# A change to a kernel

A Trainium2 kernel in Tile for eight cores. Each change is traced through the code before it is run; then its result is given, and at the end why.

## The inputs

From the reference program:

~~~python
D_MODEL = 1024
BATCH = 1
SEQ = 1024
DEPTH = 2
GRID_W = 64
CTX_LEN = 256
N_MIXERS = 2
HEAD_DIM = 64
NORM_EPS = 1e-6
ATTN_SCALE = HEAD_DIM ** -0.5
A_HEADS = 16
A_KV_HEADS = 4
A_GROUP = A_HEADS // A_KV_HEADS
A_WIDTH = A_HEADS * HEAD_DIM
A_KV_WIDTH = A_KV_HEADS * HEAD_DIM
A_IN = 2 * A_WIDTH + 2 * A_KV_WIDTH
ROPE_THETA = 10000.0
ROPE_AXIS_DIM = HEAD_DIM // 2
ROPE_HALF = ROPE_AXIS_DIM // 2
Q_BLOCK = 128
B_HEADS = 16
B_WIDTH = B_HEADS * HEAD_DIM
B_IN = 4 * B_WIDTH
WIN_R = 8
WIN_C = 16
N_A_LAYERS = (DEPTH + N_MIXERS - 1) // N_MIXERS
N_B_LAYERS = DEPTH // N_MIXERS
kernel_name = "hybrid_gqa_natten_prefix_dit"
_drawn_inputs = setup_float32
def setup_float32(seed: int = 0) -> dict:
    key = jax.random.key(0)
    ks = jax.random.split(key, 20)
    f32 = jnp.float32
    d = D_MODEL
    nrm = lambda k, shp, s: (jax.random.normal(k, shp, f32) * s)
    return {
        "x": nrm(ks[0], (BATCH, SEQ, d), 1.0),
        "c": nrm(ks[1], (BATCH, d), 1.0),
        "ctx": nrm(ks[2], (BATCH, CTX_LEN, d), 1.0),
        "c_ctx": nrm(ks[3], (d,), 1.0),
        "norm_g": 1.0 + nrm(ks[4], (DEPTH, d), 0.02),
        "w_mod": nrm(ks[5], (DEPTH, d, 3 * d), 0.5 * d ** -0.5),
        "b_mod": nrm(ks[6], (DEPTH, 3 * d), 0.01),
        "a_w_in": nrm(ks[7], (N_A_LAYERS, d, A_IN), d ** -0.5),
        "a_q_norm_g": 1.0 + nrm(ks[8], (N_A_LAYERS, HEAD_DIM), 0.02),
        "a_k_norm_g": 1.0 + nrm(ks[9], (N_A_LAYERS, HEAD_DIM), 0.02),
        "a_w_out": nrm(ks[10], (N_A_LAYERS, A_WIDTH, d), A_WIDTH ** -0.5),
        "b_w_in": nrm(ks[11], (N_B_LAYERS, d, B_IN), d ** -0.5),
        "b_rpb": nrm(ks[12], (N_B_LAYERS, B_HEADS, 2 * WIN_R - 1, 2 * WIN_C - 1), 0.02),
        "b_w_out": nrm(ks[13], (N_B_LAYERS, B_WIDTH, d), B_WIDTH ** -0.5),
        "final_norm_g": 1.0 + nrm(ks[14], (d,), 0.02),
    }
def setup_float32(seed=0):
    import zlib
    import numpy as np
    out = dict(_drawn_inputs(seed))
    spreads = {}
    factors = {'ctx': 3.171,
     'norm_g': 8.0,
     'b_mod': 8.0,
     'a_q_norm_g': 8.0,
     'a_k_norm_g': 8.0,
     'b_rpb': 59.029,
     'final_norm_g': 8.337}
    for name, (base, spread) in spreads.items():
        noise = np.random.default_rng([zlib.crc32(name.encode()), seed]).standard_normal(out[name].shape)
        drawn = base * np.exp(spread * noise) if base else spread * noise
        out[name] = __import__('jax').numpy.asarray(drawn.astype(out[name].dtype))
    for name, factor in factors.items():
        out[name] = (out[name] * factor).astype(out[name].dtype)
    return out
def setup_inputs():
    return {k: jnp.asarray(v).astype(jnp.bfloat16) for k, v in setup_float32(0).items()}
~~~

## The kernel

This version passes the check below. Parts that the changes do not touch are left out, as marked.

~~~python
import numpy as np
import ml_dtypes
from concourse import bass, mybir
F32 = mybir.dt.float32
F32R = mybir.dt.float32r
F16 = mybir.dt.float16
BF = mybir.dt.bfloat16
ACT = mybir.ActivationFunctionType
ALU = mybir.AluOpType
AX = mybir.AxisListType
G8 = [list(range(8))]
NEG = -30000.0
# ... lines 13 to 21 left out
def _tables():
    p = np.arange(128)
    d = p % 64
    axis, half, i = d // 32, (d % 32) // 16, d % 16
    inv = (10000.0 ** (-np.arange(0, 32, 2, dtype=np.float32) / 32)).astype(np.float32)
    tok = np.arange(1024)
    pos = np.stack([tok // 64, tok % 64]).astype(np.float32)
    ang = pos[axis] * inv[i][:, None]
    cos, sin = np.cos(ang), np.sin(ang) * np.where(half == 0, -1.0, 1.0)[:, None]
    tab = np.zeros((8, 128, 2, 160), np.float32)
    for r in range(8):
        tab[r, :, 0, :128] = cos[:, 128 * r:128 * r + 128]
        tab[r, :, 0, 128:] = 1.0
        tab[r, :, 1, :128] = sin[:, 128 * r:128 * r + 128]
    ident = np.eye(128, dtype=np.float32)
    block = (p[:, None] // 64 == p[None, :] // 64).astype(np.float32)
    cf = np.concatenate([ident, block], 1)
    c = np.arange(64)
    c0 = np.clip(c - 8, 0, 48)
    ok = (c[None] >= c0[:, None]) & (c[None] < c0[:, None] + 16)
    ms = np.where(ok, 0.0, NEG)
    mt = ms.T
    ch = np.zeros((128, 832), np.float32)
    ch[:, 0:128] = ident
    ch[:, 128:192] = 1.0
# ... lines 47 to 59 stand in the diff
        for dr in range(15):
            cb[h * 15 + dr, 128 + h * 15 + dr] = 1.0
            cb[h * 15 + dr, 160 + h * 15 + 14 - dr] = 1.0
    return tab, cf, ch.astype(np.float16), cb.astype(ml_dtypes.bfloat16)
LO = [0, 0, 0, 2, 4, 6, 8, 8]
NR = [8, 8, 9, 9, 9, 9, 8, 8]
UL = [(0, 4), (0, 4), (0, 5), (1, 6), (2, 7), (3, 8), (4, 8), (4, 8)]
def kernel(tc, ins, outs):
    nc = tc.nc
    out = outs[0]
    V, S, P, T = nc.vector, nc.scalar, nc.gpsimd, nc.tensor
    tab_np, cf_np, ch_np, cb_np = _tables()
    tab_d = nc.inline_tensor(tab_np, name="tabd")
    cf_d = nc.inline_tensor(cf_np, name="cfd")
    ch_d = nc.inline_tensor(ch_np, name="chd")
    cb_d = nc.inline_tensor(cb_np, name="cbd")
    pid = nc.sync.partition_id()
    with tc.sbuf_pool(name="w", bufs=1) as wp, tc.sbuf_pool(name="k", bufs=1) as kp, \
            tc.sbuf_pool(name="t", bufs=2) as tp, \
            tc.psum_pool(name="pa", bufs=2) as pa, tc.psum_pool(name="pb", bufs=4) as pb:
        def bank(shape, dt=F32, name="bk"):
            return pb.tile(shape, dt, name=name, tag="bk")
        def big(shape, dt=F32, name="bg"):
            return pa.tile(shape, dt, name=name, tag="bg")
        S.preload_act_table_set("natural_log_exp_and_others")
        dma = nc.sync.dma_start
        def after(d, ref):
            tc.add_manual_dep(d.ins, ref.ins.name, mybir.DependencyInfo(
                mybir.DependencyClass.Sync, mybir.DependencyReason.DATA), reason="queue order")
        xci = kp.tile([128, 2, 1024], BF, name="xci", tag="VC")
        xin, cin = xci[:, 0], xci[0:32, 1]
        vec = kp.tile([16, 128], BF, name="vec")
        vec2 = kp.tile([32, 128], BF, name="vec2")
        cb = kp.tile([128, 192], BF, name="cb")
        cf = kp.tile([128, 256], F32, name="cf")
        ch = kp.tile([128, 832], F16, name="ch")
        tab = kp.tile([128, 2, 160], F32, name="tab")
        wm = [wp.tile([128, 8, 384], BF, name="wm0", tag="wm")]
        wa = wp.tile([128, 8, 2560], BF, name="wa", tag="wa")
        wao = wp.tile([128, 8, 1024], BF, name="wao", tag="wao")
        gfb = wp.tile([128, 1024], BF, name="gfb")
        rp = kp.tile([30, 31], BF, name="rp")
        V.memset(vec2[:], 0.0)
        wmv = ins["w_mod"].rearrange("l (k p) c -> l p k c", p=128)
        wav = ins["a_w_in"][0].rearrange("(k p) c -> p k c", p=128)
        wbv = ins["b_w_in"][0].rearrange("(k p) c -> p k c", p=128)
        dma(out=cb[:], in_=cb_d[:, :])
        dma(out=vec[0:8, :], in_=ins["c"][0].rearrange("(a b) -> a b", b=128))
        dma(out=vec[8:16, :], in_=ins["c_ctx"][:].rearrange("(a b) -> a b", b=128))
        dma(out=cin, in_=ins["ctx"][0])
        dma(out=xin, in_=ins["x"][0])
        dma(out=wm[0][:], in_=wmv[0])
        dma(out=vec2[0:16, :], in_=ins["norm_g"][:, :].rearrange("l (a b) -> (l a) b", b=128))
        dma(out=vec2[16:22, :], in_=ins["b_mod"][:, :].rearrange("l (a b) -> (l a) b", b=128))
# ... lines 114 to 116 left out
        dma(out=rp[:], in_=ins["b_rpb"][0].rearrange("h a b -> (h a) b"))
        dma(out=ch[:], in_=ch_d[:, :])
        dma(out=cf[:], in_=cf_d[:, :])
        dma(out=wa[:, :, 1024:1280], in_=wav[:, :, 1024:1280])
        idb, idf, idh = cb[:, 0:128], cf[:, 0:128], ch[:, 0:128]
# ... lines 122 to 128 left out
        epsc = kp.tile([128, 1], F32, name="epsc")
# ... lines 130 to 162 left out
        def modsend(cc, recv, loc, al):
            return cc.remote_dma_broadcast_einops(
                al[:].rearrange("p r s v -> p r (s v)"), loc[:].rearrange("p s v -> p (s v)"),
                remote_sem=recv, repeat="R p f -> S p R f")
        def modfin(l, al):
# ... lines 168 to 172 left out
            for v in range(2):
                ref = V.scalar_tensor_tensor(a[:, v], m[:, 8:16, v], 1.0, gn, ALU.add, ALU.mult)
# ... lines 175 to 177 left out
        xT = kp.tile([128, 8, 160], F32, name="xT", tag="xT")
# ... lines 179 to 190 left out
        def ssq_mm(ps, sq, k0, n):
            for k in range(k0, k0 + n):
                T.matmul(ps[:], onr[:], sq[:, k, :], start=(k == 0), stop=(k == 7))
        def rstd_from(ps, name):
            lnv = tp.tile([128, 160], F32, name="lnv", tag="lnv")
            rb = kp.tile([128, 160], F32, name=name)
            S.activation(lnv[:], ps[:], ACT.Ln, scale=1.0 / 1024, bias=epsc[:])
            S.activation(rb[:], lnv[:], ACT.Exp, scale=-0.5)
            return rb
# ... lines 200 to 211 left out
        with tc.collective(replica_groups=G8, shared_outs=[al0[:]], sems=1) as cc:
            (recv,) = cc.sems
            inc = modsend(cc, recv, loc0, al0)
            cc.wait_inc(recv, inc, acquire=[al0[:]])
# ... lines 216 to 221 left out
        KAB = kp.tile([128, 9216], F16, name="KAB", tag="KAB")
        KA = KAB[:, 0:5120].rearrange("p (r g t) -> p r g t", r=8, g=4)
        KB = KAB[:, 5120:9216].rearrange("p (r g t) -> p r g t", r=8, g=4)
        KC = kp.tile([128, 4, 256], F16, name="KC", tag="KC")
        QB = kp.tile([128, 8, 2, 160], F16, name="QB", tag="QB")
        KBC = kp.tile([128, 4, 256], F16, name="KBC")
        for t_, v_ in ((QB, 0.0), (KBC, 1.0), (KB, 1.0)):
            P.memset(t_[64:128], v_)
        wm.append(wp.tile([128, 8, 384], BF, name="wm1", tag="wm"))
# ... lines 231 to 237 left out
        hhi = kp.tile([128, 8, 160], F16, name="hhi", tag="hhi")
        hlo = kp.tile([128, 8, 160], F16, name="hlo", tag="hlo")
# ... lines 240 to 242 left out
        for k in range(8):
            S.activation(h32[:, k, 0:128], h32[:, k, 0:128], ACT.Identity, scale=a0[:, 0, k:k + 1],
                         bias=sh0[:, 0, k:k + 1])
# ... lines 246 to 258 left out
        def qk_proj(cols, n, pool=bank):
            ps = pool([128, n, 160], name="qps")
            for k in range(8):
                for m in range(n):
                    w_ = wa[:, k, cols + 128 * m:cols + 128 * m + 128]
                    T.matmul(ps[:, m, :], w_, hhi[:, k], start=(k == 0 and m == 0), stop=False,
                             skip_group_check=True)
                    T.matmul(ps[:, m, :], w_, hlo[:, k], start=False, stop=(k == 7), skip_group_check=True)
            return ps
        class Tail:
            def __init__(self, ps, n, u):
                self.ps, self.n, self.u = ps, n, u
                self.qg = tp.tile([128, n, 160], F32, name="qg", tag="qg")
                self.rot = tp.tile([128, n, 160], F32, name="rot", tag="rot")
# ... lines 273 to 309 left out
        VA = kp.tile([128, 8, 256], F16, name="VA", tag="VA")
        VC = kp.tile([32, 8, 256], F16, name="VC", tag="VC")
# ... lines 312 to 319 left out
        QA = kp.tile([128, 8, 2, 160], F16, name="QA", tag="QA")
        def q_out(qg, m0, n):
            ms = slice(m0, m0 + n)
# ... lines 323 to 332 left out
        zo = kp.tile([128, 8, 160], F16, name="zo", tag="zo")
        m16 = kp.tile([128, 16], F16, name="m16")
        mc16 = kp.tile([128, 4], F16, name="mc16")
        mx = kp.tile([128, 16, 3], F32, name="mx")
# ... lines 337 to 357 left out
        def mrow(g):
            pr = bank([128, 512], name="mrow")
# ... lines 360 to 368 left out
        def vx(g, kc, par):
            t_ = VXa[kc // 4][:, kc % 4] if kc < 8 else VX2[:, kc - 8]
            return t_[:, 128 * g + 64 * (1 - par):128 * g + 64 * (1 - par) + 128]
        def gated(g, o_, n_, sl_):
            rl = tp.tile([128, 2, n_], F32, name="rl", tag=f"rl{n_}")
# ... lines 374 to 382 left out
        pts, ols, cqs = {}, {}, {}
        def st_(g, c2):
            qa, qb = qab(g)
            st = big([128, 2, 4, 128], name="st")
            for u in range(2):
                kc = 2 * c2 + u
                T.matmul(st[:, u], kx(KA, KC, g, kc), qa[:, :, 0:128], start=True, stop=False)
                T.matmul(st[:, u], kx(KB, KBC, g, kc), qb[:, :, 0:128], start=False, stop=True)
            pt = tp.tile([128, 2, 2, 2, 128], F16, name="pt", tag="pt")
            S.activation(pt[:].rearrange("p u a b t -> p (u a b t)"), st[:].rearrange("p u a t -> p (u a t)"),
                         ACT.Exp)
            pts[g, c2] = pt
        def pv_(g, c2):
            if c2 == 0:
                ols[g] = bank([128, 2, 2, 128], name="ol")
            for u in range(2):
                kc = 2 * c2 + u
                for par in range(2):
                    T.matmul(ols[g][:, par], vx(g, kc, par), pts[g, c2][:, u, :, par, :],
                             start=(kc == 0 and par == 0), stop=(kc == 9), skip_group_check=True)
        def cst_(g):
            qa, qb = qab(g)
            cq = bank([128, 384], name="cq") if g < 3 else big([128, 384], name="cq")
            stc = cq[:, 0:256].rearrange("p (u a t) -> p u a t", u=2, a=4)
            for u in range(2):
                T.matmul(stc[:, u], kx(KA, KC, g, 8 + u), qa[:, :, 128:160], start=True, stop=False)
                T.matmul(stc[:, u], kx(KB, KBC, g, 8 + u), qb[:, :, 128:160], start=False, stop=True)
            ptc = tp.tile([128, 2, 2, 2, 32], F16, name="ptc", tag="ptc")
            S.activation(ptc[:].rearrange("p u a b t -> p (u a b t)"), cq[:, 0:256], ACT.Exp)
            cqs[g] = (cq, ptc)
        def cpv_(g):
            cq, ptc = cqs[g]
            olc = cq[:, 256:384].rearrange("p (q a t) -> p q a t", q=2, a=2)
            for u in range(2):
                for par in range(2):
                    T.matmul(olc[:, par], vx(g, 8 + u, par), ptc[:, u, :, par, :], start=(u == 0 and par == 0),
                             stop=(u == 1), skip_group_check=True)
        def fin_(g):
            gated(g, ols[g], 128, slice(0, 128))
            gated(g, cqs[g][0][:, 256:384].rearrange("p (q a t) -> p q a t", q=2, a=2), 32, slice(128, 160))
        raw = [kp.tile([128, 64, 30], F16, name=f"raw{d}", tag=f"raw{d}") for d in range(2)]
        rpf = kp.tile([31, 2, 32], F16, name="rpf")
        def bias_raw0():
            rps = bank([31, 2, 32], name="rpps")
            for d in range(2):
                T.matmul(rps[:, d, :], rp[:], cb[0:30, 128 + 32 * d:160 + 32 * d], start=True, stop=True)
# ... lines 429 to 441 stand in the diff
            BTi = kp.tile([128, 2, 10, 64], F16, name="BTi")
            BSe = kp.tile([128, 2, 14, 64], F16, name="BSe")
            BSi = kp.tile([128, 2, 832], F16, name="BSi")
            for d, Be in ((0, BTe), (1, BSe)):
                for h in range(2):
                    for rho in range(2):
                        pr = slice(64 * rho, 64 * rho + 64)
                        st = h * 15 + 1 - rho
                        P.tensor_add(Be[pr, h], raw[d][pr, :, st:st + 14].rearrange("p c f -> p f c"),
                                     ch[pr, 192 + 64 * d:256 + 64 * d].unsqueeze(1).broadcast_to([64, 14, 64]))
            P.tensor_copy(BTi[:], BTe[:, :, 2:12])
            P.memset(BTi[:, :, 0], NEG)
            P.memset(BTi[64:128, :, 1], NEG)
            P.memset(BTi[0:64, :, 9], NEG)
            P.memset(BSi[:, :, 576:832], 0.0)
            BSv = BSi[:, :, 0:576].rearrange("p h (e c) -> p h e c", c=64)
            P.tensor_copy(BSv, BSe[:, :, 2:11])
            P.memset(BSv[0:64, :, 8], NEG)
            P.memset(BSv[64:128, :, 0], NEG)
            return BTe, BTi, BSe, BSi
        sz = kp.tile([128, 8, 160], F16, name="sz", tag="sz")
        def silu_from(dst, ps, n):
            zc = kp.tile([128, n], F32, name="zc", tag="zc")
            ze = tp.tile([128, n], F32, name="ze", tag="ze")
            S.activation(zc[:], ps, ACT.Relu, bias=c44[:])
            S.activation(ze[:], zc[:], ACT.Exp, scale=-1.0, bias=c44[:])
            S.activation(ze[:], ze[:], ACT.Ln, bias=1.0)
            S.activation(ze[:], ze[:], ACT.Exp, scale=-1.0)
            return lambda: V.tensor_mul(dst, ze[:], ps)
        def z_(b):
            n = (3, 3, 2)[b]
            ps = bank([128, n, 160], name="zps")
            for m in range(n):
                for k in range(8):
                    c_ = 1536 + 128 * (3 * b + m)
                    T.matmul(ps[:, m, :], wa[:, k, c_:c_ + 128], hhi[:, k], start=(k == 0), stop=(k == 7))
            return silu_from(sz[:, 3 * b:3 * b + n].rearrange("p a b -> p (a b)"), ps[:].rearrange("p a b -> p (a b)"), n * 160)
        ENG = mybir.EngineType
        with tc.manual_schedule(engines={ENG.PE, ENG.Activation, ENG.DVE, ENG.Pool}):
            for t_ in (VXa[0], VXa[1], VX2):
                P.memset(ones_of(t_), 1.0)
                P.memset(t_[:, :, 512:576], 1.0)
            with tc.collective(replica_groups=G8, shared_outs=[KAB[:, 0:5120], VA[:], VC[:], al1[:]], sems=1) as cc:
                (recv,) = cc.sems
                inc = cc.remote_dma_broadcast_einops(
                    KA.rearrange("p r g t -> p r (g t)"), ks[:].rearrange("p m a t -> p (m a t)"),
                    remote_sem=recv, repeat="R p f -> S p R f")
                inc += cc.remote_dma_broadcast_einops(VA[:], vsb[:], remote_sem=recv, repeat="R p f -> S p R f")
                inc += cc.remote_dma_broadcast_einops(VC[:], vcs[:], remote_sem=recv, repeat="R p f -> S p R f")
# ... lines 491 to 501 left out
                cc.wait_inc(recv, inc, acquire=[KAB[:, 0:5120], VA[:], VC[:], al1[:]])
# ... lines 503 to 507 left out
            for d in (
                    dma(out=wao[:], in_=ins["a_w_out"][0].rearrange("(k p) c -> p k c", p=128)),
                    dma(out=gfb[:], in_=ins["final_norm_g"][:].rearrange("(o c) -> o c", o=1).broadcast_to([128, 1024]))):
                after(d, kref)
            wbA = wp.tile([128, 8, 2560], BF, name="wbA", tag="wa")
            wbB = wp.tile([128, 8, 512], BF, name="wbB", tag="wm")
            for a, c_ in enumerate((1024, 1536, 0, 512, 2048)):
                after(dma(out=wbA[:, :, 512 * a:512 * a + 512], in_=wbv[:, :, c_:c_ + 512]), kref)
            after(dma(out=wbB[:], in_=wbv[:, :, 2560:3072]), kref)
# ... lines 517 to 519 left out
            for r in range(4):
                P.tensor_copy(KB[0:64, r], KA[64:128, r, :, 0:128])
            max_j(0, 1)
            qps.append(qk_proj(768, 2, big))
            tl[1].b()
            q_out(tl[1].qg, 2, 2)
# ... lines 526 to 528 left out
            zm = z_(0)
            max_j(0, 3)
            for r in range(4, 8):
                P.tensor_copy(KB[0:64, r], KA[64:128, r, :, 0:128])
            P.tensor_copy(KBC[0:64], KC[64:128])
            P.tensor_copy(v_of(VX2), VC2[:].rearrange("p c (g d) -> p c g d", g=4))
            mrow(0)
            zm()
            for i in range(2):
                V.tensor_copy(v_of(VXa[i]), VA[:, 4 * i:4 * i + 4].rearrange("p c (g d) -> p c g d", g=4))
            tl[2].b()
            zm = z_(1)
            st_(0, 0)
            max_j(1, 0)
            zm()
            for g in range(4):
                for c2 in range(5):
                    s_ = 5 * g + c2
                    if c2 < 4:
                        st_(g, c2 + 1)
                    else:
                        cst_(g)
                        if g < 3:
                            st_(g + 1, 0)
                    if g < 3 and c2 < 3:
# ... lines 554 to 561 stand in the diff
                    if s_ == 0:
                        tl[3] = Tail(qps[3], 2, 0)
                        tl[3].a()
                        q_out(tl[2].qg, 4, 2)
                        tl[3].b()
                    if s_ == 1:
                        zm = z_(2)
                    if s_ == 2:
                        zm()
                        q_out(tl[3].qg, 6, 2)
                        bias_raw0()
                        a1, sh1, gt1, _ = modfin(1, al1)
                    if 3 <= s_ < 11:
                        bias_raw(s_ - 3)
                    if s_ == 11:
                        BTe, BTi, BSe, BSi = bias_tables()
# ... lines 578 to 583 stand in the diff
                            for k in ks_:
                                for m in range((3, 3, 2)[b]):
                                    mm = 3 * b + m
                                    T.matmul(y3[b][:, m], wao[:, k, 128 * mm:128 * mm + 128], zo[:, k],
                                             start=(k == 0 and m == 0), stop=(k == 7), skip_group_check=True)
                    if s_ == 6:
                        shx = kp.tile([128, 8, 160], F16, name="shx", tag="hlo")
                        P.tensor_copy(shx[:, :, 0:128], sh1[:, 0].unsqueeze(2).broadcast_to([128, 8, 128]))
                        P.tensor_copy(shx[:, :, 128:160], sh1[:, 1].unsqueeze(2).broadcast_to([128, 8, 32]))
                        gb = kp.tile([128, 1024], F16, name="gb", tag="VC")
                        dg = kp.tile([128, 8, 128], F16, name="dg", tag="zc")
                        on16 = kp.tile([128, 128], F16, name="on16")
                        V.memset(on16[:], 1.0)
                        V.tensor_mul(dg[:], idh.unsqueeze(1).broadcast_to([128, 8, 128]),
                                     gt1[:, 0].unsqueeze(2).broadcast_to([128, 8, 128]))
                    if s_ in (11, 12):
                        a = s_ - 11
                        ps = bank([128, 512], name="gps")
# ... lines 602 to 612 stand in the diff
                V.tensor_copy(xa[:, :, 160 + v:161 + v], sh1[:, v].unsqueeze(2))
            for b, n in enumerate((3, 3, 2)):
                ms = slice(3 * b, 3 * b + n)
                for m in range(n):
                    mm = 3 * b + m
                    V.scalar_tensor_tensor(x1[:, mm, 0:128], y3[b][:, m, 0:128], gt0[:, 0, mm:mm + 1],
                                           xT[:, mm, 0:128], ALU.mult, ALU.add)
                    S.activation(xa[:, mm, 0:128], x1[:, mm, 0:128], ACT.Copy, scale=a1[:, 0, mm:mm + 1])
                cs = x1[:, ms, 128:160]
                V.tensor_mul(cs, y3[b][:, :, 128:160], gt0[:, 1, ms].unsqueeze(2).broadcast_to([128, n, 32]))
                V.tensor_add(cs, cs, xT[:, ms, 128:160])
                P.tensor_mul(xa[:, ms, 128:160], cs, a1[:, 1, ms].unsqueeze(2).broadcast_to([128, n, 32]))
                if b < 2:
# ... lines 626 to 813 stand in the diff
~~~

## The check

Each version is built for the chip and then run in the instruction-level simulator with its race detector on. The run must end, and the outputs must be finite and agree with the reference within bounds. A version can fail by a data race, a semaphore race, a deadlock, NaN or inf, wrong values, a read of memory that it has not written, or a refusal by the build. The simulator fills memory that was never written with NaN and refuses most reads of bytes that still belong to an earlier tile. Tile gives a tile its slot at its first write; tiles of one tag take their slots in the order in which the code first writes them, while other ready work may be reordered; a deadlock over slots is found when the kernel is built.

## Change 1, to the kernel above

~~~diff
--- before.py
+++ after.py
@@ -47,13 +47,9 @@
     ch[:, 192:256] = np.concatenate([mt, mt])
     ch[:, 256:320] = np.concatenate([ms, ms])
     j = np.arange(31)[:, None]
-    y = np.arange(128)[None]
-    bt = (y - 48 == j).astype(np.float32)
-    bs = (78 - y == j).astype(np.float32)
-    ch[0:31, 320:448] = bt
-    ch[0:31, 448:576] = bt
-    ch[0:31, 576:704] = bs
-    ch[0:31, 704:832] = bs
+    y = np.arange(256)[None]
+    ch[0:31, 320:576] = (y - 48 - j) % 64 == 0
+    ch[0:31, 576:832] = (78 - y - j) % 64 == 0
     cb = np.zeros((128, 192), np.float32)
     cb[:, 0:128] = ident
     for h in range(2):
@@ -429,13 +425,12 @@
             V.tensor_copy(rpf[:], rps[:])
         def bias_raw(i):
             d, q4 = i // 4, i % 4
-            bnd = ch[0:31, 320 + 256 * d:576 + 256 * d].rearrange("p (a y) -> p a y", a=2)
+            b0 = 320 + 256 * d
             ps = bank([128, 16, 30], name="bps")
             for c in range(16):
                 cc_ = q4 * 16 + c
-                for rho in range(2):
-                    T.matmul(ps[64 * rho:64 * rho + 64, c, :], bnd[:, rho, 63 - cc_:127 - cc_],
-                             rpf[:, 1 - d, 0:30], start=True, stop=True)
+                T.matmul(ps[:, c, :], ch[0:31, b0 + 63 - cc_:b0 + 191 - cc_], rpf[:, 1 - d, 0:30],
+                         start=True, stop=True)
             S.copy(raw[d][:, 16 * q4:16 * q4 + 16], ps[:])
         def bias_tables():
             BTe = kp.tile([128, 2, 14, 64], F16, name="BTe")
@@ -554,8 +549,8 @@
                         max_j(g + 1, c2 + 1)
                     elif g < 2 and c2 == 4:
                         max_j(g + 2, 0)
-                    elif g == 3 and c2 in (1, 2, 3):
-                        yproj(c2 - 1, range(6))
+                    elif g == 3 and c2 == 2:
+                        yproj(0, range(6))
                     if g < 3 and c2 == 3:
                         mrow(g + 1)
                     pv_(g, c2)
@@ -578,6 +573,9 @@
                     if c2 == 4:
                         cpv_(g)
                         fin_(g)
+                        if g == 3:
+                            yproj(1, range(6))
+                            yproj(2, range(6))
                     if g == 3 and c2 == 0:
                         y3 = [bank([128, n, 160], name="yps") for n in (3, 3, 2)]
                         def yproj(b, ks_):
@@ -602,11 +600,14 @@
                         T.matmul(ps[:], on16[:], dg[:, 4 * a:4 * a + 4].rearrange("p a b -> p (a b)"),
                                  start=True, stop=True)
                         S.copy(gb[:, 512 * a:512 * a + 512], ps[:])
-            wbo = kp.tile([128, 8, 1024], BF, name="wbo", tag="KAB")
-            dma(out=wbo[:], in_=ins["b_w_out"][0].rearrange("(k p) c -> p k c", p=128))
+            wbZ = kp.tile([128, 8, 1024], BF, name="wbZ", tag="KAB")
+            for a in range(2):
+                dma(out=wbZ[:, :, 512 * a:512 * a + 512], in_=wbv[:, :, 3072 + 512 * a:3584 + 512 * a])
             x1 = kp.tile([128, 8, 160], F32, name="x1")
             xa = tp.tile([128, 8, 162], F16, name="xa", tag="x5")
             sq1 = tp.tile([128, 8, 160], F32R, name="sq1", tag="x5")
+            QT = kp.tile([128, 2, 1024], F16, name="QT", tag="VA")
+            P.memset(QT[64:128], 0.0)
             for b in range(3):
                 yproj(b, (6, 7))
             for v in range(2):
@@ -626,188 +627,236 @@
                     P.tensor_mul(sq1[:, ms], x1[:, ms], x1[:, ms])
                 else:
                     S.activation(sq1[:, ms], x1[:, ms], ACT.Square)
-            wbZ = wp.tile([128, 8, 1024], BF, name="wbZ", tag="wao")
-            dma(out=wbZ[:], in_=wbv[:, :, 3072:4096])
-        KT = kp.tile([128, 2, 1280], F16, name="KT", tag="xT")
-        QT = kp.tile([128, 2, 1024], F16, name="QT", tag="VA")
-        V1 = tp.tile([128, 10, 192], F16, name="V1", tag="x5")
-        for t_, v_ in ((KT, 1.0), (QT, 0.0)):
-            P.memset(t_[64:128], v_)
-        snd = kp.tile([128, 2, 8, 160], F16, name="snd", tag="QA")
-        rcv = kp.tile([128, 2, 8, 160], F16, name="rcv", tag="QB")
-        ks1, qs1, kr, qr = snd[:, 0], snd[:, 1], rcv[:, 0], rcv[:, 1]
-        vs1 = kp.tile([128, 8, 160], F16, name="vs1", tag="sz")[:]
-        vr = kp.tile([128, 8, 160], F16, name="vr", tag="hlo")[:]
-        zs1 = kp.tile([128, 8, 128], F16, name="zs1", tag="KC")[:]
-        sz1 = kp.tile([128, 8, 128], F16, name="sz1", tag="zo")[:]
-        def proj(w_of, n_tok, emit):
-            for m0, n in ((0, 3), (3, 3), (6, 2)):
-                ps = bank([128, n, n_tok], name="p1")
-                for m in range(n):
-                    for k in range(8):
-                        T.matmul(ps[:, m], w_of(m0 + m, k), h1[:, k, 0:n_tok], start=(k == 0), stop=(k == 7))
-                emit(m0, n, ps)
-        def a2a(dst, src):
-            with tc.collective(replica_groups=G8, shared_outs=[dst], sems=1) as cc:
+            KT = kp.tile([128, 2, 1280], F16, name="KT", tag="xT")
+            P.memset(KT[64:128], 1.0)
+            snd = kp.tile([128, 2, 8, 160], F16, name="snd", tag="QA")
+            rcv = kp.tile([128, 2, 8, 160], F16, name="rcv", tag="QB")
+            ks1, qs1, kr, qr = snd[:, 0], snd[:, 1], rcv[:, 0], rcv[:, 1]
+            vs1 = kp.tile([128, 8, 160], F16, name="vs1", tag="sz")[:]
+            vr = kp.tile([128, 8, 160], F16, name="vr", tag="raw0")[:]
+            zs1 = kp.tile([128, 8, 128], F16, name="zs1", tag="KC")[:]
+            sz1 = kp.tile([128, 8, 128], F16, name="sz1", tag="zo")[:]
+            h1 = kp.tile([128, 8, 160], F16, name="h1")
+            ogt = kp.tile([128, 2, 8, 128], F16, name="ogt", tag="raw1")
+            og, oT = ogt[:, 0], ogt[:, 1]
+            m1 = kp.tile([128, 8, 2], F16, name="m1")
+            junk = kp.tile([128, 512], F16, name="junk", tag="hhi")
+            MB = ((0, 3), (3, 3), (6, 2))
+            def wA(base):
+                return lambda m, k: wbA[:, k, base + 128 * m:base + 128 * m + 128]
+            def wV(m, k):
+                return wA(2048)(m, k) if m < 4 else wbB[:, k, 128 * m - 512:128 * m - 384]
+            def proj(pool, w_of, src, nt, b):
+                m0, n = MB[b]
+                ps = pool([128, n, nt], name="p1")
+                for k in range(8):
+                    for m in range(n):
+                        T.matmul(ps[:, m], w_of(m0 + m, k), src[:, k, 0:nt], start=(k == 0 and m == 0),
+                                 stop=(k == 7), skip_group_check=True)
+                return ps
+            def bc(n, w):
+                return rb1[:, 0:w].unsqueeze(1).broadcast_to([128, n, w])
+            pk = [proj(big, wA(0), xa, 162, 0), proj(big, wA(0), xa, 162, 1)]
+            rps1 = bank([128, 160], name="rps1")
+            ssq_mm(rps1, sq1, 0, 8)
+            pk.append(proj(bank, wA(0), xa, 162, 2))
+            rb1 = rstd_from(rps1, "rb1")
+            for b in range(3):
+                m0, n = MB[b]
+                ms = slice(m0, m0 + n)
+                tk = tp.tile([128, n, 160], F32, name="tk", tag="qg")
+                V.tensor_mul(tk[:], pk[b][:, :, 0:160], bc(n, 160))
+                V.tensor_add(ks1[:, ms, 0:128], tk[:, :, 0:128], pk[b][:, :, 160:161].broadcast_to([128, n, 128]))
+                V.tensor_add(ks1[:, ms, 128:160], tk[:, :, 128:160],
+                             pk[b][:, :, 161:162].broadcast_to([128, n, 32]))
+            pq = [proj(pool, wA(1024), xa, 162, b) for b, pool in enumerate((bank, bank, big))]
+            for k in range(0, 8, 2):
+                th = tp.tile([128, 2, 160], F32, name="th", tag="rot")
+                V.tensor_mul(th[:], xa[:, k:k + 2, 0:160], bc(2, 160))
+                V.tensor_add(h1[:, k:k + 2], th[:], shx[:, k:k + 2])
+            for b in range(3):
+                m0, n = MB[b]
+                tk = tp.tile([128, n, 128], F32, name="tk", tag="qg")
+                V.scalar_tensor_tensor(tk[:], pq[b][:, :, 0:128], 0.125, bc(n, 128), ALU.mult, ALU.mult)
+                V.scalar_tensor_tensor(qs1[:, m0:m0 + n, 0:128], pq[b][:, :, 160:161].broadcast_to([128, n, 128]),
+                                       0.125, tk[:], ALU.mult, ALU.add)
+            V1 = tp.tile([128, 10, 192], F16, name="V1", tag="x5")
+            s1, s2, s3 = {}, {}, {}
+            def mx_mm(t):
+                c0 = LO[t] // 2
+                s1[t] = [bank([128, 512], name="s1") for _ in range(2)]
+                for h in range(2):
+                    r_ = slice(64 * h, 64 * h + 64)
+                    T.matmul(s1[t][h][:], qr[r_, t, 0:128], kr[r_, c0:c0 + 4, 0:128], start=True, stop=True)
+                s2[t] = bank([128, 2, 256], name="s2")
+                for h in range(2):
+                    r_ = slice(64 * h, 64 * h + 64)
+                    T.matmul(s2[t][:, h], qr[r_, t, 0:128], kr[r_, :, 128:160], start=True, stop=True)
+            def mr_mm(t, tx):
+                s3[tx] = ps = bank([128, 384], name="s3")
+                if tx < 8 and 2 <= tx <= 5:
+                    c0 = LO[tx] // 2
+                    for h in range(2):
+                        r_ = slice(64 * h, 64 * h + 64)
+                        T.matmul(ps[:, 256 + 64 * h:320 + 64 * h], qr[r_, tx, 0:128], kr[r_, c0 + 4, 0:64],
+                                 start=True, stop=True)
+                if t >= 0:
+                    for h in range(2):
+                        T.matmul(ps[64:65, 128 * h:128 * h + 128], m1[:, t, h:h + 1], idh, start=True, stop=True)
+                    S.activation(QT[64:65, :, 128 * t:128 * t + 128],
+                                 ps[64:65, 0:256].rearrange("o (h t) -> o h t", h=2), ACT.Copy, scale=-1.0)
+            def mx_red(t):
+                inter = 2 <= t <= 5
+                mx = tp.tile([128, 2, 3], F32, name="mx1", tag="mx1")
+                w_ = 3 if inter else 2
+                if inter:
+                    for h in range(2):
+                        V.tensor_tensor_reduce(junk[:, 0:64], s3[t][:, 256 + 64 * h:320 + 64 * h],
+                                               BSi[:, h, 512:576], 1.0, -3e38, ALU.add, ALU.max, mx[:, h, 2:3])
+                for h in range(2):
+                    if inter:
+                        b1 = BSi[:, h, 0:512]
+                    else:
+                        e0 = LO[t] - 2 * t + 7 - 1
+                        b1 = BSe[:, h, e0:e0 + 8].rearrange("p e c -> p (e c)")
+                    V.tensor_tensor_reduce(junk[:], s1[t][h][:], b1, 1.0, -3e38, ALU.add, ALU.max, mx[:, h, 0:1])
+                V.reduce_max(mx[:, :, 1], s2[t][:], axis=AX.X)
+                V.reduce_max(m1[:, t], mx[:, :, 0:w_], axis=AX.X)
+            pts1, olp = {}, {}
+            def st1_(t):
+                inter = 2 <= t <= 5
+                u0, u1 = UL[t]
+                nu = u1 - u0
+                nb = nu + 2
+                for h in range(2):
+                    st = big([128, nb, 128], name="st1")
+                    q = QT[:, h, 128 * t:128 * t + 128]
+                    for i in range(nb):
+                        kcol = 128 * (u0 + i) if i < nu else 1024 + 128 * (i - nu)
+                        T.matmul(st[:, i], KT[:, h, kcol:kcol + 128], q, start=True, stop=(i >= nu))
+                        if i < nu:
+                            f0 = 2 * t - 2 * (u0 + i)
+                            b_ = BTi[:, h, f0 + 4:f0 + 6] if inter else BTe[:, h, f0 + 6:f0 + 8]
+                            T.matmul(st[:, i], idh, b_.rearrange("p f c -> p (f c)"), start=False, stop=True)
+                    pt = tp.tile([128, 7, 128], F16, name=f"pt1{h}", tag=("pt", "pt1")[h])
+                    S.activation(pt[:, 0:nb], st[:], ACT.Exp)
+                    pts1[t, h] = pt
+            def pv1_(t):
+                u0, u1 = UL[t]
+                nu = u1 - u0
+                nb = nu + 2
+                if t % 2 == 0:
+                    olp[t // 2] = bank([128, 2, 2, 128], name="ol1")
+                ol = olp[t // 2][:, t % 2]
+                for i in range(nb):
+                    vi = u0 + i if i < nu else 8 + i - nu
+                    for h in range(2):
+                        T.matmul(ol[:, h], V1[:, vi, 64 * h:64 * h + 128], pts1[t, h][:, i],
+                                 start=(i == 0 and h == 0 and t % 2 == 0), stop=(i == nb - 1), skip_group_check=True)
+            def gate1_(p):
+                ol = olp[p]
+                rl = tp.tile([128, 2, 128], F32, name="rl1", tag="rl128")
+                S.activation(rl[0:64], ol[64:128, :, 0], ACT.Ln)
+                S.activation(rl[64:128], ol[0:64, :, 1], ACT.Ln)
+                S.activation(rl[:], rl[:], ACT.Exp, scale=-1.0)
+                V.tensor_mul(rl[:], rl[:], sz1[:, 2 * p:2 * p + 2])
+                for h in range(2):
+                    r_ = slice(64 * h, 64 * h + 64)
+                    V.tensor_mul(og[r_, 2 * p:2 * p + 2], ol[r_, :, h], rl[r_])
+            late = wp.tile([128, 16384], F16, name="late", tag="wa")
+            wo2 = late[:, 0:8192].rearrange("p (k c) -> p k c", k=8)
+            RA = late[:, 8192:16384].bitcast(BF).rearrange("p (r c) -> p r c", r=8)
+            wbo = wp.tile([128, 8, 1024], BF, name="wbo", tag="wao")
+            wbov = ins["b_w_out"][0].rearrange("(k p) c -> p k c", p=128)
+            with tc.collective(replica_groups=G8, shared_outs=[kr, qr, vr, sz1], sems=4) as cc:
+                def xch(i, dst, src):
+                    inc = cc.remote_dma_broadcast_einops(dst, src, remote_sem=cc.sems[i],
+                                                         rearrange="R p S f -> S p R f")
+                    cc.wait_inc(cc.sems[i], inc, acquire=[dst])
+                xch(0, kr, ks1)
+                xch(1, qr[:, :, 0:128], qs1[:, :, 0:128])
+                for h in range(2):
+                    r_ = slice(64 * h, 64 * h + 64)
+                    V.tensor_copy(KT[0:64, h, 0:1024].rearrange("p (r t) -> p r t", r=8), kr[r_, :, 0:128])
+                    V.tensor_copy(KT[0:64, h, 1024:1280].rearrange("p (r t) -> p r t", r=8), kr[r_, :, 128:160])
+                V.memset(V1[:, :, 64:128], 1.0)
+                for b in range(3):
+                    m0, n = MB[b]
+                    ps = proj(bank, wV, h1, 160, b)
+                    S.copy(vs1[:, m0:m0 + n], ps[:])
+                xch(2, vr, vs1)
+                for h in range(2):
+                    r_ = slice(64 * h, 64 * h + 64)
+                    q_ref = V.tensor_copy(QT[0:64, h].rearrange("p (r t) -> p r t", r=8), qr[r_, :, 0:128])
+                mx_mm(0)
+                mx_red(0)
+                def zp(b):
+                    m0, n = MB[b]
+                    ps = proj(big if b < 2 else bank, lambda m, k: wbZ[:, k, 128 * m:128 * m + 128], h1, 128, b)
+                    return silu_from(zs1[:, m0:m0 + n].rearrange("p a b -> p (a b)"),
+                                     ps[:].rearrange("p a b -> p (a b)"), n * 128)
+                zm = zp(0)
+                mx_mm(1)
+                mr_mm(0, 9)
+                mx_red(1)
+                zm()
+                zm = zp(1)
+                zp2 = zp(2)
+                zm()
+                zp2()
+                xch(3, sz1, zs1)
+                vt1 = bank([128, 8, 128], F16, name="vt1")
+                vt2 = bank([128, 2, 128], F16, name="vt2")
+                for r in range(8):
+                    T.transpose(vt1[:, r], vr[:, r, 0:128], idh)
+                for r in range(8):
+                    T.transpose(vt2[32 * (r % 4):32 * (r % 4) + 32, r // 4], vr[:, r, 128:160], idh)
+                for h in range(2):
+                    V.tensor_copy(V1[:, 0:8, 128 * h:128 * h + 64], vt1[:, :, 64 * h:64 * h + 64])
+                    V.tensor_copy(V1[:, 8:10, 128 * h:128 * h + 64], vt2[:, :, 64 * h:64 * h + 64])
+            for a in range(2):
+                d = dma(out=wbo[:, 4 * a:4 * a + 4], in_=wbov[:, 4 * a:4 * a + 4])
+                after(d, q_ref)
+            for t in range(9):
+                if t < 8:
+                    st1_(t)
+                    mr_mm(t + 1 if t < 7 else -1, t + 2)
+                    if t < 6:
+                        mx_mm(t + 2)
+                        mx_red(t + 2)
+                    P.tensor_mul(wo2[:, t], wbo[:, t], gb[:])
+                if t > 0:
+                    pv1_(t - 1)
+                    if t % 2 == 0:
+                        gate1_(t // 2 - 1)
+            with tc.collective(replica_groups=G8, shared_outs=[oT], sems=1) as cc:
+                inc = cc.remote_dma_broadcast_einops(oT, og, remote_sem=cc.sems[0], rearrange="R p S f -> S p R f")
+                cc.wait_inc(cc.sems[0], inc, acquire=[oT])
+            fin = big([128, 2, 512], name="fin")
+            for a in range(2):
+                for k in range(4):
+                    T.matmul(fin[:, a, 128 * k:128 * k + 128], x1[:, 4 * a + k, 0:128], idf, start=(k == 0), stop=False,
+                             skip_group_check=True)
+            for a in range(2):
+                for k in range(8):
+                    T.matmul(fin[:, a], oT[:, k], wo2[:, k, 512 * a:512 * a + 512], start=False, stop=(k == 7),
+                             skip_group_check=True)
+            ssq = kp.tile([128, 4], F32, name="ssq")
+            V.memset(ssq[:], 0.0)
+            sqj = kp.tile([128, 512], F16, name="sqj", tag="hhi")
+            for a in range(2):
+                S.activation(sqj[:], fin[:, a], ACT.Square, accum_out=ssq[:, a:a + 1])
+            V.tensor_add(ssq[:, 2:3], ssq[:, 0:1], ssq[:, 1:2])
+            S.activation(ssq[:, 3:4], ssq[:, 2:3], ACT.Ln, scale=1.0 / 1024, bias=epsc[:])
+            S.activation(ssq[:, 3:4], ssq[:, 3:4], ACT.Exp, scale=-0.5)
+            res = kp.tile([128, 1024], BF, name="res", tag="QA")
+            for a in range(2):
+                V.scalar_tensor_tensor(res[:, 512 * a:512 * a + 512], fin[:, a], ssq[:, 3:4],
+            gfb[:, 512 * a:512 * a + 512], ALU.mult, ALU.mult)
+            with tc.collective(replica_groups=G8, shared_outs=[RA], sems=1) as cc:
                 (recv,) = cc.sems
-                inc = cc.remote_dma_broadcast_einops(dst, src, remote_sem=recv, rearrange="R p S f -> S p R f")
-                cc.wait_inc(recv, inc, acquire=[dst])
-        def wA(base):
-            return lambda m, k: wbA[:, k, base + 128 * m:base + 128 * m + 128]
-        kp3 = []
-        for m0, n in ((0, 3), (3, 3), (6, 2)):
-            ps = bank([128, n, 162], name="pk")
-            for k in range(8):
-                for m in range(n):
-                    T.matmul(ps[:, m], wA(0)(m0 + m, k), xa[:, k], start=(k == 0 and m == 0), stop=(k == 7),
-                             skip_group_check=True)
-            kp3.append((m0, n, ps))
-        rps1 = bank([128, 160], name="rps1")
-        ssq_mm(rps1, sq1, 0, 8)
-        rb1 = rstd_from(rps1, "rb1")
-        h1 = kp.tile([128, 8, 160], F16, name="h1")
-        for m0, n, ps in kp3:
-            tk = tp.tile([128, n, 160], F32, name="tk", tag="qg")
-            V.tensor_mul(tk[:], ps[:, :, 0:160], rb1[:].unsqueeze(1).broadcast_to([128, n, 160]))
-            V.tensor_add(ks1[:, m0:m0 + n, 0:128], tk[:, :, 0:128], ps[:, :, 160:161].broadcast_to([128, n, 128]))
-            V.tensor_add(ks1[:, m0:m0 + n, 128:160], tk[:, :, 128:160], ps[:, :, 161:162].broadcast_to([128, n, 32]))
-        for k in range(0, 8, 2):
-            th = tp.tile([128, 2, 160], F32, name="th", tag="rot")
-            V.tensor_mul(th[:], xa[:, k:k + 2, 0:160], rb1[:].unsqueeze(1).broadcast_to([128, 2, 160]))
-            V.tensor_add(h1[:, k:k + 2], th[:], shx[:, k:k + 2])
-        a2a(kr, ks1)
-        proj(wA(1024), 128, lambda m0, n, ps: S.mul(qs1[:, m0:m0 + n, 0:128], ps[:], 0.125))
-        a2a(qr[:, :, 0:128], qs1[:, :, 0:128])
-        for h in range(2):
-            r_ = slice(64 * h, 64 * h + 64)
-            V.tensor_copy(KT[0:64, h, 0:1024].rearrange("p (r t) -> p r t", r=8), kr[r_, :, 0:128])
-            V.tensor_copy(KT[0:64, h, 1024:1280].rearrange("p (r t) -> p r t", r=8), kr[r_, :, 128:160])
-        for h in range(2):
-            r_ = slice(64 * h, 64 * h + 64)
-            V.tensor_copy(QT[0:64, h].rearrange("p (r t) -> p r t", r=8), qr[r_, :, 0:128])
-        ogt = kp.tile([128, 2, 8, 128], F16, name="ogt", tag="raw1")
-        og, oT = ogt[:, 0], ogt[:, 1]
-        m1 = kp.tile([128, 8, 2], F16, name="m1")
-        junk = kp.tile([128, 512], F16, name="junk", tag="hhi")
-        def l1_max(t):
-            inter = 2 <= t <= 5
-            w2 = 320 if inter else 256
-            c0 = LO[t] // 2
-            p1 = [bank([128, 512], name="s1") for _ in range(2)]
-            p2 = [bank([128, w2], name="s2") for _ in range(2)]
-            for h in range(2):
-                r_ = slice(64 * h, 64 * h + 64)
-                T.matmul(p1[h][:], qr[r_, t, 0:128], kr[r_, c0:c0 + 4, 0:128], start=True, stop=True)
-            for h in range(2):
-                r_ = slice(64 * h, 64 * h + 64)
-                T.matmul(p2[h][:, w2 - 256:w2], qr[r_, t, 0:128], kr[r_, :, 128:160], start=True, stop=True)
-                if inter:
-                    T.matmul(p2[h][:, 0:64], qr[r_, t, 0:128], kr[r_, c0 + 4, 0:64], start=True, stop=True)
-            for h in range(2):
-                mx = tp.tile([128, 2], F32, name="mx1", tag="mx1")
-                if inter:
-                    b1 = BSi[:, h, 0:512]
-                else:
-                    e0 = LO[t] - 2 * t + 7 - 1
-                    b1 = BSe[:, h, e0:e0 + 8].rearrange("p e c -> p (e c)")
-                V.tensor_tensor_reduce(junk[:], p1[h][:], b1, 1.0, -3e38, ALU.add, ALU.max, mx[:, 0:1])
-                if inter:
-                    V.tensor_tensor_reduce(junk[:, 0:320], p2[h][:], BSi[:, h, 512:832], 1.0, -3e38,
-                                           ALU.add, ALU.max, mx[:, 1:2])
-                else:
-                    V.reduce_max(mx[:, 1:2], p2[h][:], axis=AX.X)
-                V.reduce_max(m1[:, t, h:h + 1], mx[:], axis=AX.X)
-            pr = bank([128, 256], name="mr1")
-            for h in range(2):
-                T.matmul(pr[64:65, 128 * h:128 * h + 128], m1[:, t, h:h + 1], idh, start=True, stop=True)
-            S.activation(QT[64:65, :, 128 * t:128 * t + 128], pr[64:65, :].rearrange("o (h t) -> o h t", h=2),
-                         ACT.Copy, scale=-1.0)
-        l1_max(0)
-        l1_max(1)
-        proj(lambda m, k: wA(2048)(m, k) if m < 4 else wbB[:, k, 128 * m - 512:128 * m - 384], 160,
-             lambda m0, n, ps: S.copy(vs1[:, m0:m0 + n], ps[:]))
-        a2a(vr, vs1)
-        proj(lambda m, k: wbZ[:, k, 128 * m:128 * m + 128], 128,
-             lambda m0, n, ps: silu_from(zs1[:, m0:m0 + n].rearrange("p a b -> p (a b)"),
-                                         ps[:].rearrange("p a b -> p (a b)"), n * 128)())
-        a2a(sz1, zs1)
-        late = wp.tile([128, 16384], F16, name="late", tag="wa")
-        wo2 = late[:, 0:8192].rearrange("p (k c) -> p k c", k=8)
-        RA = late[:, 8192:16384].bitcast(BF).rearrange("p (r c) -> p r c", r=8)
-        def l1_att(t):
-            inter = 2 <= t <= 5
-            u0, u1 = UL[t]
-            nu = u1 - u0
-            nb = nu + 2
-            pts = []
-            for h in range(2):
-                st = big([128, nb, 128], name="st1")
-                q = QT[:, h, 128 * t:128 * t + 128]
-                for i in range(nb):
-                    kcol = 128 * (u0 + i) if i < nu else 1024 + 128 * (i - nu)
-                    T.matmul(st[:, i], KT[:, h, kcol:kcol + 128], q, start=True, stop=(i >= nu))
-                    if i < nu:
-                        f0 = 2 * t - 2 * (u0 + i)
-                        b_ = BTi[:, h, f0 + 4:f0 + 6] if inter else BTe[:, h, f0 + 6:f0 + 8]
-                        T.matmul(st[:, i], idh, b_.rearrange("p f c -> p (f c)"), start=False, stop=True)
-                pt = tp.tile([128, 7, 128], F16, name=f"pt1{h}", tag=("pt", "pt1")[h])
-                S.activation(pt[:, 0:nb], st[:], ACT.Exp)
-                pts.append(pt)
-            ol = bank([128, 2, 128], name="ol1")
-            for i in range(nb):
-                vi = u0 + i if i < nu else 8 + i - nu
-                for h in range(2):
-                    T.matmul(ol[:, h], V1[:, vi, 64 * h:64 * h + 128], pts[h][:, i], start=(i == 0 and h == 0),
-                             stop=(i == nb - 1), skip_group_check=True)
-            rl = tp.tile([128, 128], F32, name="rl1", tag="rl1")
-            S.activation(rl[0:64], ol[64:128, 0], ACT.Ln)
-            S.activation(rl[64:128], ol[0:64, 1], ACT.Ln)
-            S.activation(rl[:], rl[:], ACT.Exp, scale=-1.0)
-            V.tensor_mul(rl[:], rl[:], sz1[:, t])
-            for h in range(2):
-                r_ = slice(64 * h, 64 * h + 64)
-                V.tensor_mul(og[r_, t], ol[r_, h], rl[r_])
-        vt1 = bank([128, 8, 128], F16, name="vt1")
-        vt2 = bank([128, 2, 128], F16, name="vt2")
-        for r in range(8):
-            T.transpose(vt1[:, r], vr[:, r, 0:128], idh)
-        for r in range(8):
-            T.transpose(vt2[32 * (r % 4):32 * (r % 4) + 32, r // 4], vr[:, r, 128:160], idh)
-        V.memset(V1[:, :, 64:128], 1.0)
-        for h in range(2):
-            V.tensor_copy(V1[:, 0:8, 128 * h:128 * h + 64], vt1[:, :, 64 * h:64 * h + 64])
-            V.tensor_copy(V1[:, 8:10, 128 * h:128 * h + 64], vt2[:, :, 64 * h:64 * h + 64])
-        for t in range(8):
-            if t < 6:
-                l1_max(t + 2)
-            l1_att(t)
-            (V if t % 4 else P).tensor_mul(wo2[:, t], wbo[:, t], gb[:])
-        a2a(oT, og)
-        fin = big([128, 2, 512], name="fin")
-        for a in range(2):
-            for k in range(4):
-                T.matmul(fin[:, a, 128 * k:128 * k + 128], x1[:, 4 * a + k, 0:128], idf, start=(k == 0), stop=False,
-                         skip_group_check=True)
-        for a in range(2):
-            for k in range(8):
-                T.matmul(fin[:, a], oT[:, k], wo2[:, k, 512 * a:512 * a + 512], start=False, stop=(k == 7),
-                         skip_group_check=True)
-        ssq = kp.tile([128, 4], F32, name="ssq")
-        V.memset(ssq[:], 0.0)
-        sqj = kp.tile([128, 512], F16, name="sqj", tag="hhi")
-        for a in range(2):
-            S.activation(sqj[:], fin[:, a], ACT.Square, accum_out=ssq[:, a:a + 1])
-        V.tensor_add(ssq[:, 2:3], ssq[:, 0:1], ssq[:, 1:2])
-        S.activation(ssq[:, 3:4], ssq[:, 2:3], ACT.Ln, scale=1.0 / 1024, bias=epsc[:])
-        S.activation(ssq[:, 3:4], ssq[:, 3:4], ACT.Exp, scale=-0.5)
-        res = kp.tile([128, 1024], BF, name="res", tag="QA")
-        for a in range(2):
-            V.scalar_tensor_tensor(res[:, 512 * a:512 * a + 512], fin[:, a], ssq[:, 3:4],
-        gfb[:, 512 * a:512 * a + 512], ALU.mult, ALU.mult)
-        with tc.collective(replica_groups=G8, shared_outs=[RA], sems=1) as cc:
-            (recv,) = cc.sems
-            inc = cc.remote_dma_broadcast_einops(RA, res[:], remote_sem=recv, repeat="R p f -> S p R f")
-            cc.wait_inc(recv, inc, acquire=[RA])
-        for a in range(2):
-            nc.sync.dma_start(out=out[0].rearrange("(r p) c -> p r c", p=128)[:, 4 * a:4 * a + 4],
-                              in_=RA[:, 4 * a:4 * a + 4])
+                inc = cc.remote_dma_broadcast_einops(RA, res[:], remote_sem=recv, repeat="R p f -> S p R f")
+                cc.wait_inc(recv, inc, acquire=[RA])
+            for a in range(2):
+                nc.sync.dma_start(out=out[0].rearrange("(r p) c -> p r c", p=128)[:, 4 * a:4 * a + 4],
+                                  in_=RA[:, 4 * a:4 * a + 4])
~~~

### Trace

1. Hunks in order.
 - `_tables`: the two bands of `ch` become 256 columns wide and periodic in 64.
 - `bias_raw`: one 128-row-output matmul per column instead of two 64-row ones.
 - `yproj` partial products: block 0 at c2 = 2, blocks 1 and 2 after `fin_(3)`.
 - `wbo` in `KAB` gives way to `wbZ`; `QT` and its memset move up.
 - Layer 1 moves into the manual schedule: K and Q projections from `xa` with a shift column, one collective with four semaphores, and maxima split into `mx_mm`, `mr_mm` and `mx_red` with banks `s1`, `s2`, `s3`. Then `st1_`, `pv1_`, paired `gate1_`, and the tail.

2. Band table. For column cc_ the slice starts at 63-cc_ and is 128 wide, so y = 63-cc_+p. The highest y is 63+127 = 190, below 256. For p below 64, j = 15-cc_+p as before. For p = 64+p', y grows by 64 and modulo 64 gives the same j, which replaces the old second copy. Does the modulus add false ones? It does for y = 0..14 (j = 16..30) and y = 112..126, meaning |p-cc_| of at least 49. A window is 16 columns, so `mt` and `ms` hold -30000 there, and a finite bias of a few units leaves those entries masked. The alias is harmless.

3. `bias_raw` PSUM: 16*30*4 = 1920 bytes, one bank. Each start clears bits and no data, and each region takes one matmul. The values survive.

4. `yproj`. `def yproj` runs at g = 3, c2 = 0, ahead of its first call at c2 = 2. `range(6)` needs `zo[:, 0:6]`, which the steps for g = 0..2 fill. Banks: `ols[3]`, then `y3[0]`, then `y3[1]` and `y3[2]`, four in all; `cst_(3)` uses `big`. It fits.

5. K and Q projections. `proj` over three blocks gives 3*162*4 = 1944 bytes, within a bank. Only k = 0, m = 0 starts; the other m find clear bits and overwrite, then accumulate. That is the per-element rule the Trainium skill's page on PSUM gives. `pk[0]` and `pk[1]` use `big`; `rps1`, `pk[2]`, `pq[0]` and `pq[1]` use `bk` as `y3` and `ols[3]` are released by earlier VectorE reads; `pq[2]` waits for `pk[0]`, read earlier on that engine. Q equals 0.125*(W·xa*rb1 + W·sh), the same algebra as `h1`. Each VectorE operation has one PSUM tensor. The values hold.

6. Reused tags. `KT` in `xT` is 5120 bytes in 5120, with its memset after the last `xT` read. `QT` in `VA` is 4096 in 4096. `vr` in `raw0` is 2560 in 3840, and `raw0` is read last in `bias_tables`. `V1` is the next `x5` tile after `xa` and `sq1`; its first write, `V.memset(V1[:, :, 64:128], 1.0)`, comes after the last `xa` and `sq1` readers. `wbZ` in `KAB` is 16384 in 18432. Each earlier tile has its final reader ahead on its engine.

7. Collective. Each `xch(i, ...)` uses its own `cc.sems[i]`, so no increment can satisfy another exchange's wait. Sources are `ks1`, `qs1`, `vs1`, `zs1`, all written before being sent. `qr[:, :, 128:160]` is neither sent nor read. How the library treats a `shared_outs` entry acquired only in part is not shown, so nothing rests on it.

8. Could the four `bk` slots deadlock? At t = 0: `s3[2]`, two `s1`, `s2`, exactly four. At t = 2, `olp[0]` is live: `olp[0]`, `s3[4]`, two `s1`, and `s2[4]` is a fifth. `mx_red(4)` begins on VectorE with `V.tensor_tensor_reduce(junk[:, 0:64], s3[t]...`, which needs only `s3[4]`, and the ScalarE read of `s3[4]` needs only `mr_mm`. Both can finish with `s2` still pending, freeing the slot. At t = 4 and 5, `s3` has only the ScalarE reader. At t = 7, `mr_mm(-1, 9)` writes nothing and takes no slot. No cycle forms.

9. `ze` has two buffers: `zp(0)` is consumed by `zm()` before `zp(1)` and `zp(2)` hold both. `pt` and `pt1` have two each, and at t = 2 the oldest is freed by `pv1_(0)`, issued at t = 1. These close.

10. `gate1_`: `ol` is [128, 2, 2, 128], 2048 bytes. The start occurs only at even t, and the odd half finds clear bits. `rl1` has the `rl128` shape. Correct.

11. PE row tiles in `mx_mm`. `r_ = slice(64 * h, 64 * h + 64)` makes h = 0 contract over SBUF rows 0..63 and h = 1 over rows 64..127. `s1` keeps one bank per head. The next tile is `s2[t] = bank([128, 2, 256], name="s2")`: 2*256*4 = 2048 bytes, one bank. Both `T.matmul(s2[t][:, h], qr[r_, t, 0:128], kr[r_, :, 128:160], ...)` write it, h = 0 at columns 0..255 and h = 1 at 256..511, on all 128 partitions. Does anything order those two writes beyond the PE queue? No instruction on another engine stands between them and no semaphore is involved.

12. Does queue order suffice? The Trainium skill's page on TensorE says matmuls in distinct row groups run concurrently, starting about 4 ns apart; 256 columns take over 100 ns, so these overlap. The PSUM page says different row tiles may not access one bank at the same time, that disjoint columns still collide, and that software must synchronise them. Tile gives two TensorE instructions queue order only, and its page says to give each row tile its own PSUM tile. The removed `l1_max` met that: `p1` and `p2` were each two banks, one per head. The first instance is `mx_mm(0)`.

13. `mr_mm` repeats it for tx = 2..5: `ps[:, 256 + 64 * h:320 + 64 * h]` takes both heads' 64-row matmuls into one `s3` bank, 64 columns each. The later `m1` matmuls use all 128 rows and add no new pair. `vt2` transposes differ in column tile with full rows, which is allowed.

14. Tail: `fin` is two banks, one per a, with full-row matmuls; `wo2` is written on Pool from `wbo` and `gb`, all SBUF. Nothing further.

15. Weighing. Slots, bias table, projections and exchanges hold up. The fault is two concurrent row tiles writing one bank in `s2`, met at `mx_mm(0)` and on every later t, then again in `s3`. The forecast is a PSUM bank conflict reported as a race. The remaining doubt is whether the simulator models row-tile overlap within the PE.

Verdict before the run: it fails with a data race (chance of passing: 33 in 100).

### Result

The version failed with a data race.

~~~text
concourse.bass_interp.WorkerRaceCondition: Worker process crashed during simulation: 1 (exit code 1), 2 (exit code 1), 3 (exit code 1), 4 (exit code 1), 5 (exit code 1), 6 (exit code 1), 7 (exit code 1), 8 (exit code 1)
Worker 1 raised bass_rust.PsumBankConflict: PSUM bank conflict (core 0): PE WRITE(s2_1867) and the earlier PE WRITE(s2_1867) both use PSUM bank 6, partitions 0-31, and nothing orders them: the earlier instruction is PE instruction #1985 and engine PE is only synchronized with PE instructions through #1947. PSUM collision: two Tensor Engine matmuls from different row tiles (stationary operands at SBUF partitions 0 and 64, tiling mode 64x128) write the same PSUM bank quadrant (partitions 0-127 and 0-127) without ordering. The PE array runs different row tiles of one tiling mode concurrently; on  [cut]
Prior Instruction I-1868 :  PE Matmult wait:S[Activation_88]>=138 out=[dt.float32@s2_1867_set:[[512, 128], [1, 256]]] in=[dt.float16@rcv_1586_set+128:[[2560, 64], [160, 8], [1, 32]], dt.float16@rcv_1586_set+1280:[[2560, 64], [1, 128]]] start_tensor_calc=True stop_tensor_calc=True tile_size=(64, 128) tile_position=(0, 0) ldweights=False  layer=timed_kernel
Current Instruction I-1869 :  PE Matmult out=[dt.float32@s2_1867_set+256:[[512, 128], [1, 256]]] in=[dt.float16@rcv_1586_set+163968:[[2560, 64], [160, 8], [1, 32]], dt.float16@rcv_1586_set+165120:[[2560, 64], [1, 128]]] start_tensor_calc=True stop_tensor_calc=True tile_size=(64, 128) tile_position=(64, 0) ldweights=False  update:S[PE_88]+=2 layer=timed_kernel
Prior Instruction Traceback:
File "kernel.py", line 791, in kernel
mx_mm(0)
File "kernel.py", line 694, in mx_mm
T.matmul(s2[t][:, h], qr[r_, t, 0:128], kr[r_, :, 128:160], start=True, stop=True)
~~~

## Trying a fix

Steps 11 to 13 found this fault. I-1868 and I-1869, at tile_position (0, 0) and (64, 0), are the two heads of `s2[0]` from `mx_mm(0)`, sharing bank 6; the message is cut after "on". Both heads need one row tile, in `s3` too.

~~~diff
--- before.py
+++ after.py
@@ -691,14 +691,13 @@
                 s2[t] = bank([128, 2, 256], name="s2")
                 for h in range(2):
-                    r_ = slice(64 * h, 64 * h + 64)
-                    T.matmul(s2[t][:, h], qr[r_, t, 0:128], kr[r_, :, 128:160], start=True, stop=True)
+                    T.matmul(s2[t][:, h], QT[:, h, 128 * t:128 * t + 128], KT[:, h, 1024:1280],
+                             start=True, stop=True)
             def mr_mm(t, tx):
                 s3[tx] = ps = bank([128, 384], name="s3")
                 if tx < 8 and 2 <= tx <= 5:
-                    c0 = LO[tx] // 2
+                    k0 = 128 * (LO[tx] // 2 + 4)
                     for h in range(2):
-                        r_ = slice(64 * h, 64 * h + 64)
-                        T.matmul(ps[:, 256 + 64 * h:320 + 64 * h], qr[r_, tx, 0:128], kr[r_, c0 + 4, 0:64],
-                                 start=True, stop=True)
+                        T.matmul(ps[:, 256 + 64 * h:320 + 64 * h], QT[:, h, 128 * tx:128 * tx + 128],
+                                 KT[:, h, k0:k0 + 64], start=True, stop=True)
                 if t >= 0:
                     for h in range(2):
~~~

All four matmuls now contract over the full 128 rows, so no bank sees two row tiles. Rows 64 to 127 of `QT` are still zero for that t, because its row 64 is written only after its maximum, so the scores keep their values. `s1` keeps one bank per head, and the four slots are used as before. New waits on `KT` and `QT` all point backwards. A later race or an inaccurate value that this stop hid remains possible. Chance of passing: 76 in 100.

The patched version passed the check.

The run confirms the patch as a whole, in the simulator; the patched version was not run on a chip. It cures the fault: each `s2` and `s3` bank now gets full-height matmuls. It gives up the overlap of the two heads there, while `s1` keeps it. The sentence "Both heads need one row tile" is too strict: a bank per head would also meet the rule, as in the old `l1_max`, but it would take more of the four `bk` slots and was not tried. The `s3` hunk was not tested alone.

## Why change 1 failed

The deciding rule stands in the message and on the Trainium skill's page on PSUM: different row tiles may not access one bank at the same time, disjoint columns included. The old `l1_max` was protected by `p2 = [bank([128, w2], name="s2") for _ in range(2)]`, one bank per head.

A chip would be harmed: the PSUM page measured error 1004 for such writes at 4 or more columns.

The trace in hindsight. The forecast was right, and by the true cause; steps 11 and 12 decided it. The result settles the doubt in step 15: the simulator does model row tiles overlapping within the PE. The second place, `s3` in step 13, was not reached in the failing run; the patched version changes those lines to full-height operands as well, so it does not have it. Steps 4 and 6 rested partly on left-out lines for the shapes and earlier readers of reused tags. Step 7 left the partial acquire open; the patched version keeps it and passed.

To carry over. When several matmuls write one PSUM bank, as after a merge of per-head tiles, check the SBUF start partitions and heights of their operands: 64-row operands at partitions 0 and 64 are different row tiles, and disjoint columns or PE queue order do not make them safe. In one tiling mode and on the same bank quadrant, they need separate banks, one row tile, or a wait or an explicit drain that orders them.
